# A change to a kernel

A Trainium2 kernel in Tile. Each change is traced through the code before it is run; then its result is given, and at the end why.

## The inputs

From the reference program:

~~~python
D_MODEL = 1024
BATCH = 1
SEQ = 2048
DEPTH = 1
GRID_W = 64
CTX_LEN = 256
D_MIX = D_MODEL
D_S5 = D_MIX // 2
S5_GROUP = 16
S5_GROUPS = D_S5 // S5_GROUP
S5_STATE = 64
D_LRU = D_MIX - D_S5
LRU_HEADS = 8
LRU_HEAD_DIM = D_LRU // LRU_HEADS
CONV_W = 4
CONV_LEFT = CONV_W // 2
LRU_C = 8.0
D_IN = D_S5 + 2 * D_LRU
D_FF = -(-(8 * D_MODEL) // (3 * 256)) * 256
N_DIR = 2
EPS = 1e-6
kernel_name = "hybrid_s5_rglru_dit_block"
_drawn_inputs = setup_inputs
def setup_inputs(seed: int = 0) -> dict:
    key = jax.random.key(seed)
    ks = jax.random.split(key, 32)
    f32 = jnp.float32
    def nrm(k, shape, scale):
        return scale * jax.random.normal(k, shape, f32)
    L, G, N, P = DEPTH, S5_GROUPS, S5_STATE, S5_GROUP
    n_idx = jnp.arange(N, dtype=f32)
    a_pow_c = jax.random.uniform(ks[24], (L, N_DIR, D_LRU), f32, 0.9, 0.999)
    a0 = a_pow_c ** (1.0 / LRU_C)
    return {
        "x": nrm(ks[0], (BATCH, SEQ, D_MODEL), 1.0),
        "c": nrm(ks[1], (BATCH, D_MODEL), 1.0),
        "ctx": nrm(ks[2], (BATCH, CTX_LEN, D_MODEL), 1.0),
        "c_ctx": nrm(ks[3], (D_MODEL,), 1.0),
        "w_ada": nrm(ks[4], (L, D_MODEL, 6 * D_MODEL), D_MODEL ** -0.5),
        "b_ada": nrm(ks[5], (L, 6 * D_MODEL), 0.02),
        "norm_gains": 1.0 + nrm(ks[6], (L, 4, D_MODEL), 0.05),
        "w_in": nrm(ks[7], (L, D_MODEL, D_IN), D_MODEL ** -0.5),
        "s5_a_re": -0.5 + nrm(ks[8], (L, N_DIR, G, N), 0.01),
        "s5_a_im": math.pi * n_idx + nrm(ks[9], (L, N_DIR, G, N), 0.01),
        "s5_log_dt": jax.random.uniform(ks[10], (L, N_DIR, G), f32, math.log(1e-3), math.log(1e-1)),
        "s5_b_re": nrm(ks[11], (L, N_DIR, G, N, P), (2 * P) ** -0.5),
        "s5_b_im": nrm(ks[12], (L, N_DIR, G, N, P), (2 * P) ** -0.5),
        "s5_c_re": nrm(ks[13], (L, N_DIR, G, P, N), (2 * N) ** -0.5),
        "s5_c_im": nrm(ks[14], (L, N_DIR, G, P, N), (2 * N) ** -0.5),
        "s5_d": nrm(ks[15], (L, D_S5), 1.0),
        "s5_w_glu": nrm(ks[16], (L, D_S5, D_S5), D_S5 ** -0.5),
        "s5_b_glu": nrm(ks[17], (L, D_S5), 0.01),
        "lru_conv_w": nrm(ks[18], (L, CONV_W, D_LRU), CONV_W ** -0.5),
        "lru_conv_b": nrm(ks[19], (L, D_LRU), 0.01),
        "lru_w_rg": nrm(ks[20], (L, N_DIR, LRU_HEADS, LRU_HEAD_DIM, LRU_HEAD_DIM), LRU_HEAD_DIM ** -0.5),
        "lru_b_rg": nrm(ks[21], (L, N_DIR, D_LRU), 0.01),
        "lru_w_ig": nrm(ks[22], (L, N_DIR, LRU_HEADS, LRU_HEAD_DIM, LRU_HEAD_DIM), LRU_HEAD_DIM ** -0.5),
        "lru_b_ig": nrm(ks[23], (L, N_DIR, D_LRU), 0.01),
        "lru_lambda": jnp.log(a0) - jnp.log1p(-a0),
        "w_out": nrm(ks[25], (L, D_MIX, D_MODEL), D_MIX ** -0.5),
        "w_ffn_in": nrm(ks[26], (L, D_MODEL, 2 * D_FF), D_MODEL ** -0.5),
        "w_ffn_out": nrm(ks[27], (L, D_FF, D_MODEL), D_FF ** -0.5),
    }
def setup_inputs(seed=0):
    import zlib
    import numpy as np
    out = dict(_drawn_inputs(seed))
    spreads = {}
    factors = {'ctx': 116.838,
     's5_a_re': 64.0,
     's5_a_im': 61.112,
     's5_log_dt': 64.0,
     's5_b_re': 64.0,
     's5_b_im': 64.0,
     's5_c_re': 64.0,
     's5_c_im': 64.0,
     's5_w_glu': 2.784,
     's5_b_glu': 200.0,
     'lru_conv_b': 5.479,
     'lru_b_rg': 64.0,
     'lru_b_ig': 42.917}
    for name, (base, spread) in spreads.items():
        noise = np.random.default_rng([zlib.crc32(name.encode()), seed]).standard_normal(out[name].shape)
        drawn = base * np.exp(spread * noise) if base else spread * noise
        out[name] = jnp.asarray(drawn.astype(out[name].dtype))
    for name, factor in factors.items():
        out[name] = (out[name] * factor).astype(out[name].dtype)
    return out
~~~

## The kernel

This version passes the check below. Parts that the changes do not touch are left out, as marked.

~~~python
import math
from contextlib import ExitStack
from itertools import cycle
import concourse.bass as bass
import concourse.tile as tile
from concourse import mybir
from concourse.masks import make_identity
F32 = mybir.dt.float32
F32R = mybir.dt.float32r
I32 = mybir.dt.int32
AF = mybir.ActivationFunctionType
ALU = mybir.AluOpType
MUL, ADD, SUB = ALU.mult, ALU.add, ALU.subtract
PSUM = bass.MemoryType.PSUM
DRAM = bass.MemoryType.DRAM
D = 1024
KT = 8
SEQ = 2048
CTX = 256
# ... lines 20 to 24 left out
NJ = SEQ // T
NC_ = CTX // T
NPOS = NJ + NC_
NCOL = NJ + 2 * NC_
NPAIR = 16
EPS = 1e-6
MAGIC = 1.5 * 2.0 ** 23
TWO_PI = 2.0 * math.pi
C_C, C_BADA, C_G = 0, 16, 64
C_BGLU, C_CW, C_CB, C_BRG, C_BIG, C_LAM = 0, 4, 20, 24, 32, 40
XC = 2 + CTX + 3 + SEQ + 1
XO = XC - 3
LAT = CTX + 3
class Hybrid:
    def __init__(self, ctx, tc, A, out):
        self.ctx, self.tc, self.nc, self.A, self.out = ctx, tc, tc.nc, A, out
    def pool(self, es, name, bufs, side="left", **kw):
        kw["side"] = side
        return es.enter_context(self.tc.tile_pool(name=name, bufs=bufs, reuse_waits="tile", **kw))
# ... lines 44 to 55 left out
        mm(ps, wh, xh, start=first, stop=False)
        mm(ps, wh, xl, start=False, stop=False)
        mm(ps, wl, xh, start=False, stop=last)
    def square(self, junk, x, ss):
        self.nc.scalar.activation(junk, x, AF.Square, scale=D ** -0.5, accum_out=ss)
    def rstd(self, pool, out, ss, n, tag):
        nc, v = self.nc, self.nc.vector
        t = pool.tile([128, n], F32, name=f"rs_t{tag}")
        nc.scalar.activation(t, ss, AF.Sqrt, bias=self.eps)
# ... lines 65 to 84 left out
    def run(self):
        nc, tc, ctx = self.nc, self.tc, self.ctx
        self.cp = cp = self.pool(ctx, "const", 1)
        self.dr = ctx.enter_context(tc.tile_pool(name="dram", bufs=1, space=DRAM))
# ... lines 89 to 94 left out
        self.colsA = cp.tile([128, 96], F32, name="colsA")
# ... lines 96 to 98 left out
        self.A2 = cp.tile([128, KT], F32, name="A2")
        self.B2 = cp.tile([128, KT], F32, name="B2")
        self.g1 = cp.tile([128, D], F32, name="g1")
        self.g2 = cp.tile([128, D], F32, name="g2")
# ... lines 103 to 105 left out
        tl = lambda nm, n, sh: [d.tile(sh, F32, name=f"{nm}{i}") for i in range(n)]
# ... lines 107 to 116 left out
        self.OSD = tl("OSD", 16, [128, D])
        self.X1D = tl("X1D", 16, [128, D])
        self.VD = [[d.tile([128, 4, 512], F32, name=f"V{h}{nm}") for nm in self.OPS] for h in range(2)]
        self.AD = {nm: [d.tile([128, SEQ // 2], F32, name=f"{nm}_{f}") for f in range(NFF // 2)] for nm in self.PRODUCTS}
# ... lines 121 to 130 left out
    ENDS = (range(6), range(6, 8))
    def front(self):
        self.ies, self.ues = ExitStack(), ExitStack()
# ... lines 134 to 139 stand in the diff
            nc = self.nc
            with self.tc.manual_schedule(engines={nc.tensor.engine, nc.scalar.engine, nc.vector.engine}):
                vec = self.vectors(ves)
# ... lines 143 to 147 left out
                for _ in range(3):
                    next(prep)
                for _ in vec:
                    pass
                next(self.u)
                ves.close()
                next(self.u)
            for _ in self.u:
                next(prep, None)
            self.rest = self.rest_pass(self.ies)
            for _ in prep:
                next(self.rest)
    def mix(self):
        def run(gen, fill):
            owed = 0.0
            for want in gen:
# ... lines 164 to 170 stand in the diff
            self.ies.close()
        with ExitStack() as es:
            fill = first()
            for _ in range(self.AHEAD):
                next(fill)
            with self.tc.manual_schedule(engines={self.nc.tensor.engine}):
                run(self.s5_main(es), fill)
                for _ in fill:
                    pass
            next(lru)
        self.mm = (lru, aes, bes)
    def mix2(self):
        lru, aes, bes = self.mm
        self.fes = ExitStack()
        fill = {}
        nc = self.nc
        with self.tc.manual_schedule(engines={nc.tensor.engine, nc.scalar.engine, nc.vector.engine}):
            for kind, n in lru:
                if not fill:
                    fill = self.lru_fill(self.fes)
                for _ in range(n):
                    next(fill[kind], None)
            for f in fill.values():
                for _ in f:
                    pass
# ... lines 196 to 203 stand in the diff
        nc, A = self.nc, self.A
        p = self.pool(es, "vec", 1, side="right")
        wp = self.pool(es, "vecw", 5, side="right")
        ps = self.pool(es, "vecps", 1, space=PSUM)
# ... lines 208 to 210 left out
        nc.sync.dma_start(ra[16:64, :], A["b_ada"][0].rearrange("(k p) -> k p", p=128))
        nc.sync.dma_start(ra[64:96, :], A["norm_gains"][0].rearrange("i (k p) -> (i k) p", p=128))
        lent = [self.ht(i) for i in (7, 10, 0, 1, 2, 3, 11)] + [self.wx(i) for i in range(4)]
        ada = [q.bitcast(F32).rearrange("p a f -> p (a f)") for q in lent]
        ada += [wp.tile([128, D], F32, name="wada") for _ in range(16 - len(ada))]
        for i, w in enumerate(ada):
            k, h = divmod(i, 2)
            nc.sync.dma_start(w, A["w_ada"][0, k * 128:(k + 1) * 128, h * D:(h + 1) * D])
# ... lines 219 to 231 left out
        pa = ps.tile([128, 512], F32, name="vr0")
        nc.tensor.transpose(pa[:, :96], ra, self.ident[:96, :96])
        nc.vector.tensor_copy(self.colsA, pa[:, :96])
        nc.scalar.activation(self.cs.rearrange("p k c -> p c k"),
                             self.colsA[:, 0:16].rearrange("p (c k) -> p c k", c=2), AF.Silu)
        nc.scalar.activation(cz[:, :, 0:2], self.cs, AF.Copy)
        pb = ps.tile([128, 512], F32, name="vrb")
        vr = ps.tile([128, 512], F32, name="vr")
# ... lines 240 to 244 left out
        nc.tensor.transpose(pb[:, :48], rb, self.ident[:48, :48])
        nc.vector.tensor_copy(self.colsB, pb[:, :48])
        rows = p.tile([128, 512], F32, name="vrow")
        nc.vector.tensor_copy(rows, vr)
        acc = ps.tile([128, 512], F32, name="vr0")
        for j in range(4):
            nc.tensor.transpose(acc[:, j * 128:(j + 1) * 128], rows[:, j * 128:(j + 1) * 128], self.ident)
        av = acc.rearrange("p (j h i x) -> p h i j x", j=4, h=2, i=2)[:, :, :, :, 0:2]
        b1 = p.tile([128, 8], F32, name="b1")
        nc.vector.tensor_scalar(b1, self.colsA[:, C_BADA + 8:C_BADA + 16], 1.0, None, op0=ADD)
        bc = lambda ap: ap.rearrange("p (i j) -> p i j", i=2).unsqueeze(3).to_broadcast([128, 2, 4, 2])
        b1v, a1v = (q.rearrange("p (i j) c -> p i j c", i=2) for q in (self.B1, self.A1))
        nc.vector.tensor_tensor(b1v, av[:, 0], bc(self.colsA[:, C_BADA:C_BADA + 8]), op=ADD)
        nc.vector.tensor_tensor(a1v, av[:, 1], bc(b1), op=ADD)
        nc.vector.tensor_tensor(a1v, a1v, bc(self.colsA[:, C_G:C_G + 8]), op=MUL)
    def load_w_in(self, col0, pool, stage, place=None, late=False):
        ws = []
        src = self.A["w_in"][0].rearrange("(k p) f -> p k f", p=128)
        for m in range(len(place or range(4))):
            c0 = col0 + m * 128
            if place:
                wh, wl = (t.rearrange("p a (b f) -> p (a b) f", f=128) for t in place[m])
            else:
                wh, wl = (pool.tile([128, KT, 128], F32R, name=f"win{nm}{m}") for nm in "hl")
            raw = stage()
            self.nc.sync.dma_start(raw, src[:, :, c0:c0 + 128])
            if late:
                ws.append((wh, wl, raw))
                continue
            self.split(wh, wl, raw)
            ws.append((wh, wl))
        return ws
    HT = 12
    def ht(self, i):
        return self.htp.tile([128, 2, 512], F32R, name=f"ht{i % self.HT}")
# ... lines 280 to 296 left out
    def u_pass(self, es):
        nc, A = self.nc, self.A
        sp = self.pool(es, "us", 2)
        whole = lambda i: self.ht(i).bitcast(F32).rearrange("p a f -> p (a f)")
        def load(n):
# ... lines 302 to 307 left out
            tiles = []
# ... lines 309 to 324 left out
        def turn(n, tiles, hts, ks):
            cond = 1 if n == 0 else 0
            ntok = 128 * len(tiles)
            for k in ks:
# ... lines 329 to 331 left out
                ht = self.ht(8 * n + k)
# ... lines 333 to 343 left out
        def product(n, m, hts, after):
            ntok = 512 if n else CTX
            pu = psu.tile([128, 512], F32, name="pu")
            wh, wl = ws[m]
# ... lines 348 to 365 left out
        xs = load(0)
# ... lines 367 to 381 left out
        nxt = load(1)
# ... lines 383 to 389 left out
        raw = lambda: xp.tile([128, D], F32, name="xt").rearrange("p (k f) -> p k f", k=KT)
        for n in range(1, 5):
            nxt, nh = None, []
            if n < 4:
                nxt = load(n + 1)
# ... lines 395 to 409 left out
    def exp(self, p, x, tag, want_em1, n=(128, 32)):
# ... lines 411 to 413 left out
        xc, k, r, q, s = t("x"), t("k"), t("r"), t("q"), t("s")
# ... lines 415 to 435 left out
    def s5_prep(self, es):
        nc, A, v = self.nc, self.A, self.nc.vector
        p = self.pool(es, "s5p", 1, side="right")
        st = self.pool(es, "s5st", 2, side="right")
        ps = self.pool(es, "s5pps", 2, side="right", space=PSUM)
# ... lines 441 to 467 left out
        for c, nm in enumerate(("s5_b_re", "s5_b_im")):
# ... lines 469 to 474 left out
        for c, nm in enumerate(("s5_c_re", "s5_c_im")):
# ... lines 476 to 480 left out
        dt, _ = self.exp(p, ld, "d", False)
# ... lines 482 to 487 left out
        p1, p2 = 6.28125, 8115.0 * 2.0 ** -22
        p3 = TWO_PI - p1 - p2
# ... lines 490 to 651 left out
    def s5_tables(self, p, st, fh, fl):
# ... lines 653 to 657 left out
        for k in range(NPAIR):
# ... lines 659 to 669 left out
            nc.scalar.activation(f, f, AF.Sin, scale=-math.pi, bias=hpi)
            v.scalar_tensor_tensor(tb[:, :, 1, :], w, 2.0, f, op0=MUL, op1=MUL)
            nc.scalar.activation(w, w, AF.Square)
            nc.scalar.activation(tb[:, :, 0, :], w, AF.Identity, scale=-2.0, bias=1.0)
            nc.sync.dma_start(self.TAB[k], tb)
            yield
    def s5_main(self, es):
# ... lines 677 to 679 left out
        psv = self.pool(es, "s5psv", 2, side="right", space=PSUM)
        self.psy = psy = self.pool(es, "s5psy", 1, side="right", space=PSUM)
        mm = nc.tensor.matmul
        def load(k):
            r0 = (k % 4) * 32
            u = p.tile([128, 2, NCOL], F32, name="u", bufs=3)
# ... lines 686 to 690 left out
            pc = p.tile([128, 512], F32, name="pc", bufs=3)
            nc.sync.dma_start(pc, self.PKC[k // 4][k % 4])
            md = p.tile([128, 256], F32, name="md", bufs=3)
# ... lines 694 to 697 left out
        def states(k, d, data):
            pe, tb, u = data[:3]
            c0 = 0 if d == 0 else NC_
            pv = psv.tile([128, 2, 512], F32, name="pv")
            for c in range(2):
                for g in range(2):
                    h = slice(g * 64, (g + 1) * 64)
                    mm(pv[h, c, :NPOS], pe[:, d, c, h], u[:, g, c0:c0 + NPOS], start=True, stop=True)
            vv = pv[:, :, :NPOS] if d == 0 else pv[:, :, NPOS - 1::-1]
            cb = tb[:, d, 0, :].unsqueeze(1).to_broadcast([128, 2, NPOS])
            sb = tb[:, d, 1, :].unsqueeze(1).to_broadcast([128, 2, NPOS])
# ... lines 709 to 714 left out
            rho = self.rho[:, d * 16 + k:d * 16 + k + 1].to_broadcast([128, NPOS])
# ... lines 716 to 718 left out
            cb = tb[:, d, 0, NC_ - 1:NPOS - 1].unsqueeze(1).to_broadcast([128, 2, NJ])
            sb = tb[:, d, 1, NC_ - 1:NPOS - 1].unsqueeze(1).to_broadcast([128, 2, NJ])
            xa, xb = z.tile([128, 2, NJ], F32, name="xa"), z.tile([128, 2, NJ], F32, name="xb")
            sf = p.tile([128, 2, NJ], F32, name=f"sf{d}")
            v.tensor_tensor(xa, zs, cb, op=MUL)
# ... lines 724 to 730 stand in the diff
            yt = p.tile([128, 2, NJ], F32, name="yt")
            py = [psy.tile([128, 512], F32, name=f"py{g}")[:, :NJ] for g in range(2)]
            for g in range(2):
# ... lines 734 to 747 left out
        for k in range(NPAIR):
            sts = [states(k, 0, data)]
            nxt = load(k + 1) if k + 1 < NPAIR else None
            yield self.S5_FILL
            sts.append(states(k, 1, data))
# ... lines 753 to 755 left out
            data = nxt
# ... lines 757 to 759 left out
    def rest_pass(self, es):
        nc = self.nc
        st = self.pool(es, "ist", 2)
        ps = self.pool(es, "ips", 2, space=PSUM)
        MORE = 4
        places = cycle([lambda i=i: self.wx(i) for i in range(MORE)] + [lambda i=i: self.ht(i) for i in range(32, 40)])
        def fetch(n, k):
            ntok = 512 if n else CTX
            ht = next(places)()
            y = st.tile([128, 512], F32, name="hty", bufs=4)
            nc.sync.dma_start(y[:, :ntok], self.HD[n][k][:, :ntok])
            self.split(ht[:, 0, :ntok], ht[:, 1, :ntok], y[:, :ntok])
            return ht
        hts = self.hts
        for n, after in ((4, 0), (0, 1), (1, 2), (2, 3), (3, None)):
            ntok = 512 if n else CTX
            nxt = []
            def more(upto):
                if after is not None:
                    nxt.extend(fetch(after, k) for k in range(len(nxt), upto))
            for i in range(6 if n else 2):
                more(min(MORE, i + 1 if n else 2 * i + 2))
                pu = ps.tile([128, 512], F32, name="pu")
                wh, wl = self.wrest[i]
                for k in range(KT):
                    self.mm3(pu[:, :ntok], wh[:, k, :], wl[:, k, :], hts[k][:, 0, :ntok], hts[k][:, 1, :ntok],
                             k == 0, k == KT - 1)
                self.end_rest(n, i + 2, pu, st.tile([128, 512], F32, name="iev"))
                yield 5.4 if n else 2.8
            more(KT)
# ... lines 790 to 798 stand in the diff
        lam = cB[:, C_LAM:C_LAM + 8]
        z, w, s2, q, ccol, ncol = sm("lz"), sm("lw"), sm("ls2"), sm("lq"), sm("lc"), sm("lnc")
        v.tensor_scalar(z, lam, -1.0, None, op0=MUL)
        v.tensor_tensor(z, z, lam, op=ALU.min)
        w, _ = self.exp(p, z, "l", False, (128, 8))
# ... lines 804 to 812 left out
        v.tensor_tensor(q, q, w, op=MUL)
        v.tensor_scalar(z, lam, -1.0, 0.0, op0=MUL, op1=ALU.max)
        v.tensor_tensor(q, q, z, op=ADD)
# ... lines 816 to 828 stand in the diff
                    hs = slice(h * 64, (h + 1) * 64)
# ... lines 830 to 861 stand in the diff
        def scans(d, r, i_, t):
            v.tensor_tensor(i_, i_, t, op=MUL)
            if d == 0:
                scan(t[:, 0:CTX], r[:, 0:CTX], i_[:, 0:CTX], 0.0)
                scan(t[:, LAT:XO], r[:, LAT:XO], i_[:, LAT:XO], t[:, CTX - 1:CTX])
            else:
                scan(t[:, CTX - 1::-1], r[:, CTX - 1::-1], i_[:, CTX - 1::-1], 0.0)
                scan(t[:, XO - 1:LAT - 1:-1], r[:, XO - 1:LAT - 1:-1], i_[:, XO - 1:LAT - 1:-1], t[:, 0:1])
        rows = lambda q, t0, n: q[:, LAT:XO].rearrange("p (c t r) -> p c t r", c=8, t=T)[:, :, t0:t0 + n]
        def gated(m, y, gg, t0=0, n=T):
            cs = slice(t0 * SEQ // T, (t0 + n) * SEQ // T)
# ... lines 873 to 910 stand in the diff
                yield "o", 1
                if m == 3:
                    yield "a", 1
                for h in halves:
                    s = pb.tile([128, H], F32, name="lsq", bufs=2)
                    sq = s[:, :h.stop - h.start]
                    nc.scalar.activation(sq, r[:, h], AF.Square)
                    v.scalar_tensor_tensor(ts[d][:, h], sq, 1.0, ts[d][:, h], op0=ADD, op1=MUL)
                yield "o", 1
                if m == 3:
# ... lines 921 to 941 stand in the diff
                gg = ri[1][1][:, :SEQ]
                nc.sync.dma_start(gg, self.GGD[m])
            y = xc if m < 3 else ts[0]
            if m < 3:
# ... lines 946 to 959 stand in the diff
        return raw
    def split_w_out(self, pool, raws):
        ws = []
        for k, raw in enumerate(raws):
            wh, wl = pool.tile([128, D], F32R, name=f"woh{k}"), pool.tile([128, D], F32R, name=f"wol{k}")
            self.split(wh, wl, raw)
            ws.append((wh, wl))
        return ws
    def mm3r(self, ps, xh, xl, wh, wl, first, last):
        mm = self.nc.tensor.matmul
        mm(ps, xh, wh, start=first, stop=False)
        mm(ps, xh, wl, start=False, stop=False)
        mm(ps, xl, wh, start=False, stop=last)
    def lru_fill(self, es):
        nc, A, v = self.nc, self.A, self.nc.vector
        p = self.pool(es, "gw", 1, side="right")
        st = self.pool(es, "gst", 2, side="right")
        ps = self.pool(es, "gps", 4, side="right", space=PSUM)
        wg = p.tile([128, 4, 512], F32, name="wg")
        nc.sync.dma_start(wg, A["s5_w_glu"][0].rearrange("(k p) f -> p k f", p=128))
        W = 256
        self.evict = lambda: None
        def unit(end):
            self.evict()
            self.evict = end
        def load_g(n):
            y = st.tile([128, 4, W], F32, name="gy", bufs=3)
            nc.sync.dma_start(y, self.YD[:, :, n])
            return y
        def load_o(i):
            y = st.tile([128, 4, 128], F32, name="osy", bufs=4)
            nc.sync.dma_start(y, self.YS5[:, :, i * 128:(i + 1) * 128])
            return y
        gy = [load_g(n) for n in range(2)]
        wo = [self.raw_w_out(p.tile([128, D], F32, name=f"wo{k}"), k) for k in range(4)]
        def glu():
            for n in range(8):
                if n < 6:
                    gy.append(load_g(n + 2))
                z = st.tile([128, 4, W], F32, name="gz")
                for m0 in (0, 2):
                    pg = ps.tile([128, 2, W], F32, name="pgl")
                    for m in (m0, m0 + 1):
                        for k in range(4):
                            nc.tensor.matmul(pg[:, m - m0], wg[:, k, m * 128:(m + 1) * 128], gy[n][:, k],
                                             start=k == 0, stop=k == 3)
                    def end(n=n, m0=m0, pg=pg, z=z):
                        for m in (m0, m0 + 1):
                            nc.scalar.activation(z[:, m], pg[:, m - m0], AF.Sigmoid,
                                                 bias=self.colsB[:, C_BGLU + m:C_BGLU + m + 1])
                        if m0:
                            v.tensor_tensor(z, z, gy[n], op=MUL)
                            nc.sync.dma_start(self.YS5[:, :, n * W:(n + 1) * W], z)
                    unit(end)
                    yield
        def out():
            ys = [load_o(i) for i in range(2)]
            for i in range(16):
                if i < 14:
                    ys.append(load_o(i + 2))
                o = st.tile([128, D], F32, name="oso")
                for h in range(2):
                    cs = slice(h * 512, (h + 1) * 512)
                    po = ps.tile([128, 512], F32, name="pgl")
                    for k in range(4):
                        nc.tensor.matmul(po, ys[i][:, k], wo[k][:, cs], start=k == 0, stop=k == 3)
                    def end(i=i, h=h, o=o, po=po, cs=cs):
                        nc.scalar.activation(o[:, cs], po, AF.Copy)
                        if h:
                            nc.scalar.dma_start(self.OSD[i], o)
# ... lines 1030 to 1051 stand in the diff
            yield
            end = None
            for i in range(3):
                pa = ps.tile([128, 512], F32, name="pgl")
                for k in range(0, KT, 2):
# ... lines 1057 to 1060 left out
                    load()
                    load()
                    if end:
# ... lines 1064 to 1072 stand in the diff
                            nc.tensor.matmul(pr, sel[:, h, :], acc, start=True, stop=True)
                            nc.scalar.activation(self.g1[:, h * 512:(h + 1) * 512], pr, AF.Copy)
                        return
                    pr = ps.tile([128, 512], F32, name="pgl")
                    for m in range(8):
                        nc.tensor.matmul(pr[:, 2 * m:2 * m + 1], acc[:, m % 4 * 128:(m % 4 + 1) * 128],
                                         sel[:, m // 4, 0:1], start=True, stop=True)
                    pv = pr[:, 0:16].rearrange("p (m t) -> p m t", t=2)[:, :, 0]
# ... lines 1081 to 1091 stand in the diff
        nc, A = self.nc, self.A
        for k in range(KT):
            w = tile()
            nc.sync.dma_start(w, A["w_ada"][0, k * 128:(k + 1) * 128, i * D:(i + 1) * D])
            c = self.cs[:, k, 0:1]
            if k == 0:
                nc.gpsimd.tensor_scalar(acc, w, c, 0.0, op0=MUL, op1=ADD)
            else:
                nc.gpsimd.tensor_scalar(w, w, c, 0.0, op0=MUL, op1=ADD)
                nc.gpsimd.tensor_tensor(acc, acc, w, op=ADD)
            yield
    def ada_row(self, g, i, gi, rows, bank):
        nc = self.nc
        gain, bias = rows(), rows()
        nc.sync.dma_start(gain, self.A["norm_gains"][0, gi:gi + 1, :].to_broadcast([128, D]))
        nc.sync.dma_start(bias, self.A["b_ada"][:, i * D:(i + 1) * D].to_broadcast([128, D]))
        for h in range(2):
# ... lines 1109 to 1111 left out
            nc.vector.tensor_tensor(g[:, cs], bias[:, cs], pa, op=ADD)
            nc.vector.tensor_tensor(g[:, cs], gain[:, cs], g[:, cs], op=MUL)
    OPS = ("B11", "T1", "T2", "B21", "T3", "B22", "T4")
    def ffn(self):
        nc, A, v = self.nc, self.A, self.nc.vector
        xsrc = A["x"][0].rearrange("(b p t) d -> b p t d", b=2, t=T)
        with ExitStack() as es:
# ... lines 1119 to 1121 left out
            xes, oes, yes, fes = (ExitStack() for _ in range(4))
# ... lines 1123 to 1126 left out
            pst = self.pool(es, "fpst", 2, space=PSUM)
            pso = self.pool(oes, "fpso", 3, space=PSUM)
            wo = self.wo
            def tile_out(it):
                o = ow.tile([128, D], F32, name="oy", bufs=3)
# ... lines 1132 to 1137 left out
                xt = xp.tile([128, D], F32, name="fx1", bufs=3)
                nc.sync.dma_start(xt, xsrc[it % 2, :, it // 2, :])
                for h in range(2):
                    cs = slice(h * 512, (h + 1) * 512)
                    po = pso.tile([128, 512], F32, name=f"fpg{h}")
                    for k in range(4):
                        self.mm3r(po, yh[:, k], yl[:, k], wo[k][0][:, cs], wo[k][1][:, cs], k == 0, k == 3)
                    v.tensor_tensor(o[:, cs], po, o[:, cs], op=ADD)
                return it, xt, o
            junk = xp.tile([128, D], mybir.dt.bfloat16, name="fjunk")
            def residual(it, xt, o):
# ... lines 1149 to 1151 left out
                v.scalar_tensor_tensor(o, o, rs, self.g1, op0=MUL, op1=MUL)
# ... lines 1153 to 1155 left out
            def norm(xt):
# ... lines 1157 to 1159 left out
                xn = xp.tile([128, D], F32, name="xn", bufs=6)
                nc.scalar.activation(xn, xt, AF.Copy, scale=rs)
                return xn
            def turned(xns, q, y, vec=False):
# ... lines 1164 to 1166 left out
                if vec:
                    v.tensor_scalar(y, tp, self.A2[:, q:q + 1], self.B2[:, q:q + 1], op0=MUL, op1=ADD)
                else:
                    nc.scalar.activation(y, tp, AF.Identity, scale=self.A2[:, q:q + 1], bias=self.B2[:, q:q + 1])
                return y
            def turn(n, xns, ks):
                V = dict(zip(self.OPS, self.VD[n // 2]))
                for k in ks:
                    fy = lambda nm, p=xp: p.tile([128, 512], F32, name=nm, bufs=2)
                    if n == 0:
                        b11, b21 = (turned(xns, q, first[:, q]) for q in (k, k + 4))
                        self.split(self.pre[0][:, k, 0], self.pre[0][:, k, 1], b11)
                        nc.sync.dma_start(V["B21"][:, k], b21)
                    elif n == 1:
                        b11, b21 = first[:, k], first[:, k + 4]
# ... lines 1182 to 1191 left out
                    else:
                        for i, nm in enumerate(("T3", "B22") if n % 2 else ("B11", "B21")):
                            nc.sync.dma_start(V[nm][:, k], turned(xns, k + 4 * i, fy(f"fy{i}"), n == 3 and i))
            first = fp.tile([128, KT, 512], F32, name="fy")
            self.pre = [self.hop.tile([128, 4, 2, 512], F32R, name=f"op{i}") for i in range(self.NPRE)]
            outs, res, xns = [], [], []
            for it in range(17):
                if it < 16:
                    outs.append(tile_out(it))
                if it >= 1:
                    res.append(residual(*outs[it - 1]))
                if 2 <= it < 17:
                    xns.append(norm(*res[it - 2]))
                for n in range(3):
                    ks = {6: (0, 1), 7: (2, 3)}.get(it - 4 * n)
                    if ks:
                        turn(n, xns[4 * n:4 * n + 4], ks)
# ... lines 1209 to 1215 stand in the diff
            self.wes.close()
            def tail():
                for r in res[len(xns):]:
                    xns.append(norm(*r))
                turn(3, xns[12:], range(4))
                xes.close()
            self.ffn_in(tail)
        self.ffn_out()
    def sums(self, half, k, pool, tag, bufs):
        nc, v = self.nc, self.nc.vector
        V = dict(zip(self.OPS, self.VD[half]))
        a, b = (pool.tile([128, 1024], F32, name=f"{tag}{i}" if bufs == 1 else tag, bufs=bufs) for i in range(2))
        b11, b21, b12, b22 = a[:, :512], a[:, 512:], b[:, :512], b[:, 512:]
        for nm, y in (("B11", b11), ("T3", b12), ("B22", b22), ("B21", b21)):
            nc.sync.dma_start(y, V[nm][:, k])
        for nm, o, x, y in (("T1", b11, b12, b11), ("T3", b12, b22, b12), ("T2", b22, b22, b11), ("T4", b21, b22, b21)):
            v.tensor_tensor(o, x, y, op=SUB)
            nc.sync.dma_start(V[nm][:, k], o)
# ... lines 1234 to 1242 left out
    def load_w_in2(self, ff):
        raw = []
        for g in range(2):
            r = self.wrp.tile([128, KT, 128], F32, name="fraw")
            f0 = g * DF + ff * 128
            self.nc.sync.dma_start(r, self.A["w_ffn_in"][0, :, f0:f0 + 128].rearrange("(k p) f -> p k f", p=128))
            raw += [r[:, 0:4], r[:, 4:8]]
        return raw
    def ffn_in(self, tail):
        nc, A, v = self.nc, self.A, self.nc.vector
        with ExitStack() as es:
# ... lines 1254 to 1256 left out
            ps = self.pool(es, "fps", 6, space=PSUM)
            def weights(raw):
                a11, a12, a21, a22 = raw
                s = [self.wrp.tile([128, 4, 128], F32, name=f"fs{i}", bufs=1) for i in range(3)]
# ... lines 1261 to 1267 left out
                for src in (a11, s[0], s[1], a12, s[2], s[3], a22):
# ... lines 1269 to 1274 left out
                    ws.append(w)
                return ws
            stage = lambda: ep.tile([128, D], F32, name="faf", bufs=2)
            g2 = self.ada_sum(5, self.g2, stage)
            order = [f + h * (NFF // 2) for f in range(NFF // 2) for h in range(2)]
            for half in range(2):
                ops = [None] * 7 if half else self.pre + [None] * (7 - self.NPRE)
                for step in range(NFF):
                    if half == 0 and step in (4, 6, 8, 10):
                        self.sums(1, step // 2 - 2, ep, "faf", 2)
                    if half == 0 and 11 <= step < 20:
                        next(g2, None)
                    if (half, step) == (0, 20):
                        self.ada_row(self.g2, 5, 3, stage, lambda: ps.tile([128, 512], F32, name="fp"))
# ... lines 1289 to 1341 left out
        for nm, y in (("S3", s3), ("S1", a21), ("S2", a11), ("S4", a12)):
            nc.sync.dma_start(AD[nm][f], y)
    PRODUCTS = {"A11": "B11", "A12": "B21", "S1": "T1", "S2": "T2", "S4": "B22", "S3": "T3", "A22": "T4"}
    def ffn_out(self):
        nc, A, v = self.nc, self.A, self.nc.vector
        osrc = self.out[0].rearrange("(b p t) d -> b p t d", b=2, t=T)
        NK, LAST, H = NFF // 2, self.LAST, D // 2
        with ExitStack() as es:
# ... lines 1350 to 1354 left out
            ps = self.pool(es, "gops", 1, space=PSUM)
# ... lines 1356 to 1358 left out
            def block(nm, k):
                raw = st.tile([128, H], F32, name="graw", bufs=4)
# ... lines 1361 to 1380 left out
            def load(an, bn, k, ts):
                raw = matrix(bn, k, ts[0] > 0)
# ... lines 1383 to 1476 left out
~~~

## The check

Each version is built for the chip and then run in the instruction-level simulator with its race detector on. The run must end, and the outputs must be finite and agree with the reference within bounds. A version can fail by a data race, a semaphore race, a deadlock, NaN or inf, wrong values, a read of memory that it has not written, or a refusal by the build. The simulator fills memory that was never written with NaN and refuses most reads of bytes that still belong to an earlier tile. Tile gives a tile its slot at its first write; tiles of one tag take their slots in the order in which the code first writes them, while other ready work may be reordered; a deadlock over slots is found when the kernel is built. The race detector takes semaphore waits and drains, with what follows from them, as order. Queue order serves between TensorE's matmuls and transposes, except in the row-tile case below; on another engine it does not order a compute instruction's write after an earlier compute instruction's read, whatever the distance. It also counts as data races, when nothing orders them, two engines on one PSUM bank and 32-partition quadrant, reads included; two matmuls from different row tiles of one tiling mode into one bank and quadrant; and two Pool instructions in which different Q7 cores both read or both write the same 16 partitions, the cores being counted from each operand's start partition. A wait on an engine's compute instruction covers its earlier compute instructions. Most reads of SBUF or PSUM bytes last written under another tensor's name are refused, padding included.

## Change 1, to the kernel above

~~~diff
--- before.py
+++ after.py
@@ -134,6 +134,8 @@
         self.wip = self.pool(self.ies, "winp", 1)
         self.wxp = self.pool(self.ies, "winx", 1)
         self.htp = self.pool(self.ies, "htp", 1)
+        for i in (8, 9, 4, 5, 6, 7, 0, 1, 2, 3, 10, 11):
+            self.ht(i)
         with ExitStack() as pes, ExitStack() as ves:
             prep = self.s5_prep(pes)
             next(prep)
@@ -164,7 +166,7 @@
                 owed += want
                 while owed > 0:
                     owed -= next(fill, 1e9)
-        aes, bes, self.wes = ExitStack(), ExitStack(), ExitStack()
+        aes, bes, self.wes, self.les = ExitStack(), ExitStack(), ExitStack(), ExitStack()
         lru = self.lru(aes, bes)
         def first():
             yield from self.rest
@@ -196,8 +198,6 @@
             self.evict()
     def mix3(self):
         lru, aes, bes = self.mm
-        aes.close()
-        self.wo = self.split_w_out(self.pool(self.wes, "wo_b", 1), self.woraw)
         self.fes.close()
         bes.close()
     def vectors(self, es):
@@ -724,7 +724,7 @@
             v.tensor_tensor(xb, zs, sb, op=MUL)
             r = (lambda q: q) if d == 0 else (lambda q: q[:, ::-1])
             v.tensor_tensor(sf[:, 0], r(xa[:, 0]), r(xb[:, 1]), op=SUB)
-            v.tensor_tensor(sf[:, 1], r(xa[:, 1]), r(xb[:, 0]), op=ADD)
+            self.last_sf = v.tensor_tensor(sf[:, 1], r(xa[:, 1]), r(xb[:, 0]), op=ADD)
             return sf
         def outputs(k, data, sts):
             u, pc, md = data[2:]
@@ -790,9 +790,10 @@
             hts = nxt
     def lru(self, es, bes):
         nc, A, v = self.nc, self.A, self.nc.vector
-        self.lrup = p = self.pool(es, "lru", 1)
-        p2 = self.pool(es, "lru2", 2)
-        ps = self.pool(es, "lrups", 2, space=PSUM)
+        p = self.pool(es, "lru", 1)
+        p2 = self.pool(self.les, "lru2", 2)
+        p3 = self.pool(self.les, "lru3", 1)
+        ps = self.pool(self.les, "lrups", 2, space=PSUM)
         cB = self.colsB
         CH = [(c0, min(512, XO + 1 - c0)) for c0 in range(0, XO + 1, 512)]
         sm = lambda nm: p.tile([128, 8], F32, name=nm)
@@ -816,13 +817,13 @@
         v.tensor_scalar(ccol, q, 8.0, None, op0=MUL)
         v.tensor_scalar(ncol, q, -8.0, None, op0=MUL)
         def load(m):
-            xs = p.tile([128, XC], F32, name="xs")
+            xs = p3.tile([128, XC], F32, name="xs")
             nc.gpsimd.memset(xs[:, 0:2], 0.0)
             nc.gpsimd.memset(xs[:, 2 + CTX:2 + LAT], 0.0)
             nc.gpsimd.memset(xs[:, XC - 1:XC], 0.0)
             nc.sync.dma_start(xs[:, 2:2 + CTX], self.XRD[m][:, 0:CTX])
             nc.sync.dma_start(xs[:, 2 + LAT:XC - 1], self.XRD[m][:, CTX:CTX + SEQ])
-            wr = p.tile([128, 4, 128], F32, name="lwr")
+            wr = p3.tile([128, 4, 128], F32, name="lwr")
             nc.gpsimd.memset(wr, 0.0)
             for i, nm in enumerate(("lru_w_rg", "lru_w_ig")):
                 for h in range(2):
@@ -830,32 +831,34 @@
                     nc.sync.dma_start(wr[hs, i::2, hs], A[nm][0, :, 2 * m + h].rearrange("d a b -> a d b"))
             return xs, wr
         def conv(m, xs):
-            xc = p2.tile([128, XO + 1], F32, name="xc")
+            xc = p3.tile([128, XO + 1], F32, name="xc", bufs=2)
             cw = lambda i: cB[:, C_CW + i * 4 + m:C_CW + i * 4 + m + 1]
             nc.gpsimd.memset(xc[:, XO:], 0.0)
             v.tensor_scalar(xc[:, :XO], xs[:, 0:XO], cw(0), cB[:, C_CB + m:C_CB + m + 1], op0=MUL, op1=ADD)
             for i in range(1, 4):
                 v.scalar_tensor_tensor(xc[:, :XO], xs[:, i:i + XO], cw(i), xc[:, :XO], op0=MUL, op1=ADD)
             return xc
-        def parts(wr, xc):
-            wh, wl = (p.tile([128, 4, 128], F32R, name=nm, bufs=2) for nm in ("lwh", "lwl"))
+        def part_tiles():
+            return (tuple(p.tile([128, 4, 128], F32R, name=nm, bufs=2) for nm in ("lwh", "lwl")),
+                    [tuple(p.tile([128, n], F32R, name=f"{nm}{j}") for nm in ("xh", "xl")) for j, (c0, n) in enumerate(CH)])
+        def parts(wr, xc, tiles=None):
+            (wh, wl), ps_ = tiles or part_tiles()
             self.split(wh, wl, wr)
-            ps_ = []
-            for j, (c0, n) in enumerate(CH):
-                xh, xl = (p.tile([128, n], F32R, name=f"{nm}{j}") for nm in ("xh", "xl"))
+            for (c0, n), (xh, xl) in zip(CH, ps_):
                 self.split(xh, xl, xc[:, c0:c0 + n])
-                ps_.append((xh, xl))
             return wh, wl, ps_
-        def gates(m, d, wh, wl, parts):
-            ri = [(pb.tile([128, XO + 1], F32, name=nm, bufs=1) if (2 * m + d) % 3 == 2 else
-                   p2.tile([128, XO + 1], F32, name=nm)) for nm in ("lr", "li")]
-            for (c0, n), (xh, xl) in zip(CH, parts):
+        def gate_tiles(m, d):
+            return [pb.tile([128, XO + 1], F32, name=nm, bufs=1) if (2 * m + d) % 3 == 2 else
+                    p2.tile([128, XO + 1], F32, name=nm) for nm in ("lr", "li")]
+        def gates(m, d, ri, wh, wl, parts):
+            for j, ((c0, n), (xh, xl)) in enumerate(zip(CH, parts)):
                 for gt, cb in ((0, C_BRG), (1, C_BIG)):
                     pg = (psb if gt else ps).tile([128, 512], F32, name="pg")
                     self.mm3(pg[:, :n], wh[:, d * 2 + gt], wl[:, d * 2 + gt], xh, xl, True, True)
                     nc.scalar.activation(ri[gt][:, c0:c0 + n], pg[:, :n], AF.Sigmoid,
                                          bias=cB[:, cb + d * 4 + m:cb + d * 4 + m + 1])
-            return ri
+                if j == 1 and m and d == 0:
+                    yield "g", 1
         H = (XO + 1) // 2
         halves = (slice(0, H), slice(H, XO + 1))
         scan = lambda o, a, b, x0: v.tensor_tensor_scan(o, a, b, x0, op0=MUL, op1=ADD)
@@ -873,38 +876,41 @@
             gv = gg[:, cs].rearrange("p (t r c) -> p t r c", t=n, c=8)
             v.tensor_tensor(gv, rows(y, t0, n).rearrange("p c t r -> p t r c"), gv, op=MUL)
             nc.sync.dma_start(self.YLRU[:, m, cs], gg[:, cs])
+        first, ri = part_tiles(), [gate_tiles(0, d) for d in range(2)]
         xs, wr = load(0)
-        xc = conv(0, xs)
-        x = parts(wr, xc)
+        with self.tc.issue_after(self.last_sf.ins):
+            xc = conv(0, xs)
+        x = parts(wr, xc, first)
         yield None
         pb = self.pool(bes, "lrub", 2, side="right")
         psb = self.pool(bes, "lrupsb", 2, side="right", space=PSUM)
-        yield "g", 4
+        yield from gates(0, 0, ri[0], *x)
         xs, wr = load(1)
-        ri, old = [gates(0, 0, *x)], None
         yield "g", 3
-        ri.append(gates(0, 1, *x))
+        yield from gates(0, 1, ri[1], *x)
+        old = None
+        times = lambda d: v.tensor_tensor(ri[d][1], ri[d][1], xc, op=MUL)
         for m in range(4):
-            for d in range(2):
-                v.tensor_tensor(ri[d][1], ri[d][1], xc, op=MUL)
+            times(0)
             if old:
                 gated(*old)
             if m < 3:
                 xn = conv(m + 1, xs)
             else:
+                times(1)
                 gg = pb.tile([128, XO + 1], F32, name="li", bufs=1)[:, :SEQ]
                 nc.sync.dma_start(gg, self.GGD[m])
-                raws = [p2.tile([128, XO + 1], F32, name="xc") for _ in range(2)]
+                raws = [p3.tile([128, XO + 1], F32, name="xc", bufs=2) for _ in range(2)]
                 self.woraw = [self.raw_w_out(raws[k // 2][:, k % 2 * D:(k % 2 + 1) * D], 4 + k) for k in range(4)]
             ts = [pb.tile([128, XO + 1], F32, name="lt") for _ in range(2)]
             for d in range(2):
                 nc.scalar.activation(ts[d], ri[d][0], AF.Tanh, scale=ccol[:, d * 4 + m:d * 4 + m + 1])
                 if d:
                     yield "o", 1
-                elif m < 3:
+                    if m == 3:
+                        yield "a", 1
+                else:
                     yield "g", 1
-                else:
-                    yield "a", 1
             for d in range(2):
                 r = ri[d][0]
                 nc.scalar.activation(r, r, AF.Exp, scale=ncol[:, d * 4 + m:d * 4 + m + 1])
@@ -921,21 +927,22 @@
                     yield "a", 1
             if m < 3:
                 x = parts(wr, xn)
+                times(1)
             for d in range(2):
                 nc.scalar.activation(ts[d], ts[d], AF.Sqrt)
                 if d == 0:
                     yield "o", 1
-                if m == 3:
-                    yield "a", 1
             if m == 3:
-                for _ in range(6):
+                for i in range(8):
                     yield "o", 1
-                    yield "a", 1
+                    if i < 7:
+                        yield "a", 1
             if m < 2:
                 xs, wr = load(m + 2)
             nxt = []
             if m < 3:
-                nxt.append(gates(m + 1, 0, *x))
+                nxt.append(gate_tiles(m + 1, 0))
+                yield from gates(m + 1, 0, nxt[0], *x)
             scans(0, *ri[0], ts[0])
             scans(1, *ri[1], ts[1])
             if m < 3:
@@ -946,14 +953,17 @@
                 v.tensor_tensor(y[:, LAT:XO], ts[0][:, LAT:XO], ts[1][:, LAT:XO], op=ADD)
             old = m, y, gg
             if m < 3:
-                yield "og"[m < 2], 3
-            if m < 3:
-                nxt.append(gates(m + 1, 1, *x))
+                yield "g", 2
+                nxt.append(gate_tiles(m + 1, 1))
+                yield from gates(m + 1, 1, nxt[1], *x)
                 xc = xn
             ri = nxt
         for t0, n in ((0, 2), (2, 6)):
             v.tensor_tensor(rows(y, t0, n), rows(ts[0], t0, n), rows(ts[1], t0, n), op=ADD)
             gated(*old, t0, n)
+        self.les.close()
+        es.close()
+        self.wo = self.split_w_out(self.pool(self.wes, "wo_b", 1), self.woraw)
         yield "a", 99
     def raw_w_out(self, raw, k):
         self.nc.sync.dma_start(raw, self.A["w_out"][0, k * 128:(k + 1) * 128, :])
@@ -1030,22 +1040,22 @@
                     unit(end)
                     yield
         def ada():
-            few = self.lrup.tile([128, 4, 128], F32, name="lwr").rearrange("p a f -> p (a f)")
+            aux = p.tile([128, 4, 512], F32, name="wg")
+            few, acc, gain, bias = aux[:, 0], aux[:, 1], aux[:, 2:4].rearrange("p a f -> p (a f)"), self.g2
             cz, sel = few[:, :256].rearrange("p (k c) -> p k c", c=32), few[:, 256:].rearrange("p (h c) -> p h c", h=2)
             nc.gpsimd.memset(few, 0.0)
             nc.scalar.activation(cz[:, :, 0], self.cs[:, :, 0], AF.Copy)
             for q in range(4):
                 nc.gpsimd.memset(sel[q * 32:q * 32 + 1, q % 2, :], 1.0)
-            gb = self.lrup.tile([128, XC], F32, name="xs")[:, :2 * D].rearrange("p (i f) -> p i f", i=2)
-            nc.sync.dma_start(gb[:, 0], A["norm_gains"][0, 1:2, :].to_broadcast([128, D]))
-            nc.sync.dma_start(gb[:, 1], A["b_ada"][:, 2 * D:3 * D].to_broadcast([128, D]))
+            nc.sync.dma_start(gain, A["norm_gains"][0, 1:2, :].to_broadcast([128, D]))
+            nc.sync.dma_start(bias, A["b_ada"][:, 2 * D:3 * D].to_broadcast([128, D]))
             ws = []
             def load():
                 i, k = divmod(len(ws), KT)
                 if i < 3:
                     w = st.tile([128, 4, W], F32, name=("gy", "gy", "gy", "gz", "gz")[len(ws) % 5],
                                 **({"bufs": 3} if len(ws) % 5 < 3 else {})).rearrange("p a f -> p (a f)")
-                    nc.sync.dma_start(w, A["w_ada"][0, k * 128:(k + 1) * 128, (i + 2) * D:(i + 3) * D])
+                    self.last_ada = nc.sync.dma_start(w, A["w_ada"][0, k * 128:(k + 1) * 128, (i + 2) * D:(i + 3) * D])
                     ws.append(w)
             for _ in range(5):
                 load()
@@ -1064,9 +1074,8 @@
                         end()
                         end = None
                     yield
-                acc = self.lrup.tile([128, 4, 128], F32R, name="lwh", bufs=2).bitcast(F32).rearrange("p a f -> p (a f)")
                 nc.scalar.activation(acc, pa, AF.Copy)
-                def end(i=i, acc=acc):
+                def end(i=i):
                     if i == 0:
                         for h in range(2):
                             pr = ps.tile([128, 512], F32, name="pgl")
@@ -1081,11 +1090,11 @@
                     nc.scalar.activation(self.B2 if i == 1 else self.A2, pv, AF.Copy)
             end()
             yield
-            bias = lambda i: self.colsA[:, C_BADA + 8 * i:C_BADA + 8 * i + 8]
-            v.tensor_tensor(self.g1, gb[:, 1], self.g1, op=ADD)
-            v.tensor_tensor(self.g1, gb[:, 0], self.g1, op=MUL)
-            v.tensor_tensor(self.B2, self.B2, bias(3), op=ADD)
-            v.tensor_tensor(self.A2, self.A2, bias(4), op=ADD)
+            col = lambda i: self.colsA[:, C_BADA + 8 * i:C_BADA + 8 * i + 8]
+            v.tensor_tensor(self.g1, bias, self.g1, op=ADD)
+            v.tensor_tensor(self.g1, gain, self.g1, op=MUL)
+            v.tensor_tensor(self.B2, self.B2, col(3), op=ADD)
+            v.tensor_tensor(self.A2, self.A2, col(4), op=ADD)
             v.scalar_tensor_tensor(self.A2, self.A2, 1.0, self.colsA[:, C_G + 16:C_G + 24], op0=ADD, op1=MUL)
         return {"g": glu(), "o": out(), "a": ada()}
     def ada_sum(self, i, acc, tile):
@@ -1209,7 +1218,8 @@
                 if it == 11:
                     fes.close()
                 if it == 13:
-                    self.raw = self.load_w_in2(0)
+                    with self.tc.issue_after(self.last_ada.ins):
+                        self.raw = self.load_w_in2(0)
                 if it == 15:
                     yes.close()
             oes.close()
~~~

### Trace

1. The hunks, in order.
 - `front`: twelve unwritten `self.ht(i)` calls before `s5_prep`; tags `ht0`..`ht11`.
 - `mix`: a new stack `self.les`.
 - `mix3`: `aes.close()` and `split_w_out` removed; both move to the end of `lru`.
 - `outputs`/`states`: `self.last_sf` keeps a VectorE instruction.
 - `lru` pools: `lru2`, `lrups` and the new `lru3` on `les`; `xs`, `lwr`, `xc` move to `lru3`.
 - `parts`, `gates`: tile creation split off; `gates` becomes a generator with one `yield "g", 1` for m>0, d=0.
 - Prologue: `yield "g", 4` removed; `conv(0, xs)` under `issue_after`.
 - m loop: `times(0)`, `times(1)`; the fill yields redistributed among "g", "o" and "a".
 - Tail: `les.close()`, `es.close()`, `self.wo = ...`, then `yield "a", 99`.
 - `ada`: scratch moves to a second tile of tag `wg`, and to `self.g2`.
 - `ffn`: `load_w_in2(0)` under `issue_after(self.last_ada.ins)`.

2. The `ht` calls. Do they take slots? A tile gets its slot at its first write, and these are never written. No byte is accessed through them, so no new read follows from them.

3. Pool stack order. Left side: `lru` on `aes`, then `lru2` and `lru3` on `les`. The tail closes `les` and then `es`, so last opened is first closed. `wo_b` then opens at the base. `lrub` and the fill pools are on the right and close as `fes`, then `bes`. This is consistent.

4. Is `woraw` clobbered by `wo_b`? `wo_b` holds 8 tiles of 4096 B = 32768 B. XO = 2307. `lru` holds lwh/lwl at 2*2*2048 = 8192 B, and xh/xl at 2*2308*4 = 18464 B, plus small tiles: about 27 KB. `lru2` is 4*9232 = 36928 B, so `lru3` starts beyond 63 KB and its `xc` tiles lie clear of the 32 KB. The raws are read where no `wo_b` tile lands. The `lr` bytes that `wo_b` may overlap have their last readers traced earlier. No cycle.

5. Slots of `lr`/`li`. The index 2m+d goes to `lru2` for 0, 1, 3, 4, 6, 7 and to `pb` for 2 and 5. Index 3 (m=1, d=1) takes index 0's slot, whose last use, `scans(0, *ri[0], ts[0])`, is traced before `gates(m + 1, 1, ...)`. Index 4 takes index 1's (m=0, finished). Index 7 takes index 4's, scanned at m=2. `ri` for m=0 uses only `lru2`, so the missing `pb` is not touched at that point. Closed.

6. Slots of `xc`, bufs=2. At m=3 two raws take the slots of `xc` of m=2 and m=3. `gated(*old)` reads the first before, and `times(0)`, `times(1)` read the second before the raws are created. Closed. For m<3, `times(1)` comes before `ts[0]`/`ts[1]` are added into `y = xc`. Closed.

7. Fill counts. `mix2` does `for _ in range(n): next(fill[kind], None)`, so the text order of accesses follows these yields. `glu` yields 16 times: unit 1 is (n=0, m0=0), unit 2 is (0, 2), unit 3 is (1, 0), unit 4 is (1, 2). The store `nc.sync.dma_start(self.YS5[:, :, n * W:(n + 1) * W], z)` sits in `end` of the m0=2 unit, and `unit(end)` runs the previous end only when the next unit is traced. The total of new "g": 3 + (1+1+2)*3 + 1 = 16, and all come before the first "a".

8. Tag `wg` with bufs 1: can `aux` deadlock? The first "a" is at m=3 after Tanh d=1, when g=16. Every matmul reading the first `wg` tile is already traced, so the memset of `few` waits only on earlier work. Closed. `acc` is now a single region: its previous reader `end()` is called inside the k loop, before `nc.scalar.activation(acc, pa, AF.Copy)`. Closed. `self.g2` is read into `g1` before `ada_sum(5, self.g2, stage)` rewrites it. Closed.

9. When does `out` start, compared with `glu`? `out` begins with `ys = [load_o(i) for i in range(2)]`, and at i=0 `ys.append(load_o(i + 2))`. `load_o(2)` reads YS5 columns 256:384, that is, n=1, W=256.
 - Before the change: "g" 4 + 3 = 7, then 1 at m=0, d=0, so 8 units precede the first "o". The end of unit 4 had run at unit 5.
 - After the change: `yield from gates(0, 0, ri[0], *x)` yields nothing, since `j == 1 and m and d == 0` is false for m=0. Then `yield "g", 3` gives 3. `gates(0, 1, ...)` yields nothing. At m=0, d=0, `yield "g", 1` gives 4. At d=1, `yield "o", 1` starts `out`.

 With g=4, ends 1 to 3 have run and the end of unit 4 is still in `self.evict`. So the store of columns 256:512 is not yet traced when `load_o(2)` is traced. `load_o(0)` and `load_o(1)` are fine: the end of unit 2 ran at unit 3.

10. Does the rest of m=0 repair it? The "o" yields of m=0 are 1 (Tanh), 4 (Exp and square, two for each d) and 1 (Sqrt, d=0): six, with g still 4. The fifth starts i=2 and calls `load_o(4)`, columns 512:640, n=2. Unit 6, which produces it, has not been traced at all. The next "g" comes from `gates(1, 0)`, after all six. So this is more than an off-by-one in the evict: two loads, of 2 and of 4, are ahead of their stores. In m=1, g reaches 8 before the next "o"; the 7th starts i=3 and loads 5 (n=2, unit 6, done), the 9th loads 6 and the 11th loads 7 (n=3, unit 8). At the 9th the end of unit 8 has run through the 7th's `unit(end)`, so these are fine.

11. What does the simulator meet? Dependencies follow the traced order, so the later store of YS5 columns 256:512 waits for the load as a write after read; the load waits for nothing that fills these columns. The printed lines have no other writer of YS5; its allocation is in left-out lines. The DMA into `osy` for i=2 thus reads DRAM columns never written (NaN fill). It is ordered, so no data race, and no cycle arises, so the build goes on.

12. Remaining places. `conv(0)` under `issue_after(self.last_sf.ins)`: `last_sf` is set by `states` long before `next(lru)`, and the edge points backwards. `last_ada` is set in `ada`, before `ffn`. Each edge runs to an earlier instruction of its own engine. Closed.

13. Weighing. Pools, slots, scratch reuse and added edges close. The one fault is certain on every schedule: `out` starts after 4 `glu` units where its third load needs the end of the fourth, and its fifth load needs the sixth. The forecast is a read of never-written memory in YS5; the same fault could be reported as the NaN it brings in, which ranks second.

Verdict before the run: it reads memory that it has not written, or goes out of bounds (chance of passing: 5 in 100).

### Result

The version produced NaN or inf.

~~~text
NonfiniteError: YS5_127 has 65536 nan elements, 100%
~~~

## Trying a fix

Steps 9 and 10 found this fault. The 65536 NaN elements that the message counts in `YS5_127` are 128 * 4 * 128, one whole `load_o` slice; `yield "g", 3` set it off. A repair must supply six `glu` units before the first "o".

~~~diff
--- before.py
+++ after.py
@@ -887,5 +887,5 @@
         yield from gates(0, 0, ri[0], *x)
         xs, wr = load(1)
-        yield "g", 3
+        yield "g", 5
         yield from gates(0, 1, ri[1], *x)
         old = None
~~~

Six units now precede the first "o", so the end of unit 4 is traced before `load_o(2)`. The first `out` unit runs the end of unit 6, well before `load_o(4)` at the fifth "o". Later totals are 10, 14 and at least 16, enough for loads 5 to 15. The requests sum to 18, and `next(..., None)` absorbs the two surplus ones. The remaining risk is a fault in `ada`, `wo_b` or `ffn` that the NaN hid; it weighs lightly. Chance of passing: 86 in 100.

The patched version passed the check.

The pass confirms the count; the patch cures the order. Its "must supply six `glu` units before the first "o"" is too strong: five satisfy `load_o(2)`, and the end of the sixth is needed only by the fifth "o". Nor did `yield "g", 3` set the fault off: the diff leaves that line as it was and removes the `yield "g", 4` before it. Two units leave later fill slots, whose last two "g" requests become empty. Bounding the loads in `out` was another place. The patched version was not run on a chip.

## Why change 1 failed

The rule comes from the code: a load traced ahead of its writer has nothing to wait for, and `unit(end)` runs a store one unit late. Before the change 4 + 3 + 1 = 8 units came before the first `yield "o", 1`, which protected `load_o(2)` and `load_o(4)`. A chip would read stale DRAM bytes: harm by the code's order, not run.

The trace in hindsight. The cause was found in steps 9 and 10, but the outcome was misranked, so the forecast as worded was not right. Step 13 put the read of never-written memory first and NaN "second", though step 11 had itself named the "NaN fill" that the DMA reads. Step 11 rested on left-out lines for other writers of YS5; a view that is NaN throughout fits there being none for it. The failing run left what is read from `wo_b` and `aux` open; the patched version passes with those lines unchanged.

To carry over. When a change redistributes yields that interleave a producer generator with a consumer generator, recount the producer's traced stores, deferred ends included, before each consumer load of what the producer stores. Where such a load from a float DRAM tile precedes the first store of its bytes in trace order, expect the NaN fill to be reported; where an older write fills them, the load takes old values.
